# A change to a kernel

A Trainium2 kernel in Tile for eight cores. Each change is traced through the code before it is run; then its result is given, and at the end why.

## The inputs

From the reference program:

~~~python
D_MODEL = 1024
BATCH = 1
SEQ = 512
DEPTH = 1
CHUNK = 64
Q_BLOCK = 128
N_MEM = 256
EPS = 1e-6
GLA_HEADS = 4
GLA_DK = D_MODEL // 16
GLA_DV = D_MODEL // 8
GLA_LOWRANK = 16
GLA_TAU = 16.0
FOX_HEADS = 8
FOX_DH = D_MODEL // 16
MEM_HEADS = 4
MEM_DH = D_MODEL // 8
D_FF = 4 * D_MODEL
N_BRANCH = 3
GLA_K = GLA_HEADS * GLA_DK
GLA_V = GLA_HEADS * GLA_DV
FOX_W = FOX_HEADS * FOX_DH
MEM_W = MEM_HEADS * MEM_DH
PROJ_SIZES = (GLA_K, GLA_K, GLA_V, GLA_V, GLA_LOWRANK, FOX_W, FOX_W, FOX_W, FOX_HEADS, MEM_W, N_BRANCH * D_MODEL)
D_IN = 2 * GLA_K + 2 * GLA_V + GLA_LOWRANK + 3 * FOX_W + FOX_HEADS + MEM_W + N_BRANCH * D_MODEL
kernel_name = "hybrid_gla_fox_memory_gated_block"
_drawn_inputs = setup_float32
def setup_float32(seed: int = 0) -> dict:
    key = jax.random.key(0)
    ks = jax.random.split(key, 20)
    f32 = jnp.float32
    def nrm(k, shape, fan_in):
        return jax.random.normal(k, shape, f32) * (fan_in ** -0.5)
    def gain(k, shape):
        return 1.0 + 0.02 * jax.random.normal(k, shape, f32)
    L = DEPTH
    return {
        "x": jax.random.normal(ks[0], (BATCH, SEQ, D_MODEL), f32),
        "mem": jax.random.normal(ks[1], (BATCH, N_MEM, D_MODEL), f32),
        "g_mix": gain(ks[2], (L, D_MODEL)),
        "w_in": nrm(ks[3], (L, D_MODEL, D_IN), D_MODEL),
        "w_alpha_up": nrm(ks[4], (L, GLA_LOWRANK, GLA_K), GLA_LOWRANK),
        "b_alpha": 0.02 * jax.random.normal(ks[5], (L, GLA_K), f32),
        "b_forget": jax.random.uniform(ks[6], (L, FOX_HEADS), f32, 1.0, 5.0),
        "g_gla_head": gain(ks[7], (L, GLA_HEADS, GLA_DV)),
        "g_mem": gain(ks[8], (L, D_MODEL)),
        "w_mem_kv": nrm(ks[9], (L, D_MODEL, 2 * MEM_W), D_MODEL),
        "w_gla_o": nrm(ks[10], (L, GLA_V, D_MODEL), GLA_V),
        "w_fox_o": nrm(ks[11], (L, FOX_W, D_MODEL), FOX_W),
        "w_mem_o": nrm(ks[12], (L, MEM_W, D_MODEL), MEM_W),
        "w_out": nrm(ks[13], (L, D_MODEL, D_MODEL), D_MODEL),
        "g_ffn": gain(ks[14], (L, D_MODEL)),
        "w_ff1": nrm(ks[15], (L, D_MODEL, D_FF), D_MODEL),
        "w_ff2": nrm(ks[16], (L, D_FF, D_MODEL), D_FF),
        "g_final": gain(ks[17], (D_MODEL,)),
    }
def setup_float32(seed=0):
    import zlib
    import numpy as np
    out = dict(_drawn_inputs(seed))
    spreads = {}
    factors = {'g_mix': 3.76,
     'b_alpha': 8.0,
     'g_gla_head': 23.076,
     'g_mem': 8.0,
     'g_ffn': 11.998,
     'g_final': 8.231}
    for name, (base, spread) in spreads.items():
        noise = np.random.default_rng([zlib.crc32(name.encode()), seed]).standard_normal(out[name].shape)
        drawn = base * np.exp(spread * noise) if base else spread * noise
        out[name] = __import__('jax').numpy.asarray(drawn.astype(out[name].dtype))
    for name, factor in factors.items():
        out[name] = (out[name] * factor).astype(out[name].dtype)
    return out
def setup_inputs():
    return {k: jnp.asarray(v).astype(jnp.bfloat16) for k, v in setup_float32(0).items()}
~~~

## The kernel

This version passes the check below. Parts that the changes do not touch are left out, as marked.

~~~python
import numpy as np
import ml_dtypes
import concourse.bass as bass
from concourse import mybir
GROUPS = [list(range(8))]
# ... lines 6 to 46 stand in the diff
        self.psum = {}
        self.bias = 0
        self.tune = TUNE
    def add(self, eng, dur, r, w, fn, alloc=None, dma=0, late=740, at=0):
        self.ops.append(dict(eng=eng, dur=dur, r=r.split(), w=w.split(), fn=fn, alloc=alloc or {}, dma=dma, late=late, at=at, bias=self.bias))
    def schedule(self, engines, arrive, banks=8):
        ops = self.ops
        n = len(ops)
        writers, users, preds = {}, {}, [set() for _ in ops]
# ... lines 56 to 61 left out
        for i, o in enumerate(ops):
# ... lines 63 to 67 left out
            for k in o["r"]:
                if k in bank_users:
                    bank_users[k].add(i)
        for k, ws in writers.items():
            if k.startswith("junk"):
                continue
            if len(ws) > 1:
                raise KeyError("two writers " + k)
        succ = [[] for _ in ops]
        for i in range(n):
            preds[i].discard(i)
# ... lines 79 to 85 stand in the diff
                return ops[a]["dma"] + ops[a]["late"]
            if ops[a]["eng"] == "T":
                return 30 if ops[b]["eng"] == "T" else 200
            return 127 if ops[a]["eng"] == ops[b]["eng"] else 145
        tail = [0] * n
        seen, topo = [len(p) for p in preds], [i for i in range(n) if not preds[i]]
        for i in topo:
            for j in succ[i]:
                seen[j] -= 1
                if seen[j] == 0:
                    topo.append(j)
        if len(topo) != n:
            raise ValueError("cycle")
# ... lines 99 to 109 stand in the diff
        while ready:
            best = None
            for e in engines:
                cand = []
                for i, t in ready.items():
                    if e not in ops[i]["eng"]:
                        continue
                    s = max(t, free[e])
                    need = len(ops[i]["alloc"])
# ... lines 119 to 129 left out
                if len(ops[i]["eng"]) == 2:
                    oth = "AV"["VA".index(e)]
                    if max(ready[i], free[oth]) + dur(ops[i], oth) < f:
                        s, f = s + 1, f
                        key = (max(s, max(ready[i], free[oth])) + 1, -tail[i], i, e, s)
                        if best is None or key < best:
                            best = key
                        continue
                key = (s, -tail[i], i, e, s)
                if best is None or key < best:
                    best = key
            if best is None:
                raise ValueError("banks")
# ... lines 143 to 148 stand in the diff
                dmaq = q + o["dma"]
                fin[i] = dmaq + o["late"] - o["dma"] - o["late"]
            else:
# ... lines 152 to 158 stand in the diff
                if k in left:
# ... lines 160 to 165 stand in the diff
                npred[j] -= 1
                if npred[j] == 0:
                    ready[j] = max([fin[p] + lat(p, j) for p in preds[j]] + [arrive.get(k, 0) for k in ops[j]["r"]] + [ops[j]["at"]])
        if len(order) != n:
            raise ValueError("unscheduled")
        self.span = max(fin.values())
        return sorted(order), bank_of
    def emit(self, engines, pool, arrive):
        for o in self.ops:
            o["bias"] += self.tune.get(o["w"][0], 0)
        order, bank_of = self.schedule("AVGTS", arrive)
        for s, _, i, e in order:
            o = self.ops[i]
            for k, (shape, dt) in o["alloc"].items():
                self.psum[k] = pool.tile(shape, dt, name=f"b{bank_of[k]}", tag=f"b{bank_of[k]}", bufs=1)
# ... lines 181 to 186 stand in the diff
        "g_gla_head": (None, HEAD, "hbm"),
        "w_gla_o": (None, None, ALL),
        "w_fox_o": (None, None, ALL),
        "w_mem_o": (None, None, ALL),
        "w_out": (None, None, ALL),
        "g_ffn": (None, ALL),
        "w_ff1": (None, None, ALL),
        "w_ff2": (None, ALL, None),
    }
def kernel(tc, ins, outs):
    nc = tc.nc
    bf = mybir.dt.bfloat16
# ... lines 199 to 201 left out
    OP = mybir.AluOpType
    AX = mybir.AxisListType
    out = outs[0]
    V, A, G, T, S = nc.vector, nc.scalar, nc.gpsimd, nc.tensor, nc.sync
# ... lines 206 to 216 left out
    t_cbf = nc.inline_tensor(np.concatenate([cm, sel, mL, mU, bo], 1).astype(ml_dtypes.bfloat16), name="cbf")
    ET = mybir.EngineType
    H2 = range(2)
    AGP = "R p f -> S p R f"
    with tc.sbuf_pool(name="sb", bufs=1) as P, tc.psum_pool(name="ps", bufs=1) as PP:
        def sb(shape, dt, name):
            return P.tile(shape, dt, name=name)
        def sbh(shape, dt, name, n=2):
            return [sb(shape, dt, f"{name}{h}") for h in range(n)]
        ev_g = sbh([128, 8, 256], bf, "ev_g")
        ev_mm = sbh([128, 8, 128], bf, "ev_mm")
        ev_m = sbh([128, 8, 256], bf, "ev_m")
# ... lines 229 to 238 stand in the diff
            BH = 8000
            op = plan.add
            B = plan.psum
            def xch(r, w, dma, dst, src, **kw):
                def go(e):
                    sm = sems.pop(0)
                    inc = cc.remote_dma_broadcast_einops(dst, src, remote_sem=sm, **kw)
                    cc.wait_inc(sm, inc, acquire=[dst])
                op("G", 60, r, w, go, dma=dma)
            def cp(e, out_, in_):
                if e is A:
                    A.copy(out_, in_)
                else:
                    e.tensor_copy(out_, in_)
            def mulc(e, out_, in_, col):
                if e is A:
                    A.mul(out_, in_, col)
                else:
                    e.tensor_scalar(out_, in_, col, None, OP.mult)
            def ad(n, extra=0):
# ... lines 259 to 265 stand in the diff
            w_up = sb([32, 2, 64], bf, "w_up")
            bfg = sb([1, 1], bf, "bfg")
            gf8 = sb([8, 128], bf, "gf8")
            w_gf = sb([128, 8, 128], bf, "w_gf")
            w_gqk = sb([128, 8, 2, 64], bf, "w_gqk")
            w_fqk = sb([128, 8, 2, 64], bf, "w_fqk")
            w_v = sb([128, 8, 3, 64], bf, "w_v")
# ... lines 273 to 283 stand in the diff
            V.memset(half[:], -0.5)
            wz = sb([128, 512], bf, "wz")
            V.memset(wz[:], 0.0)
            epsc = sb([128, 1], f32, "epsc")
            V.memset(epsc[:], EPS)
            V.memset(gm8[:], 0.0)
            V.memset(w_gf[:], 0.0)
            dmy = sb([1, 4], f32, "dmy")
            A.dma_start(out=gm8[0:8, :], in_=ins["g_mix"][0].rearrange("(k p) -> k p", p=128))
            A.dma_start(out=gm8[17:18, 0:64], in_=ins["g_gla_head"][0])
# ... lines 294 to 303 stand in the diff
            G.dma_start(out=gf8[:], in_=ins["g_final"].rearrange("(k p) -> k p", p=128))
            pid = nc.partition_id()
            hid = pid // 2
            win = ins["w_in"][0].rearrange("(k p) f -> p k f", p=128)
            S.dma_start(out=w_gf[:, :, 0:16], in_=win[:, :, 1536:1552])
            S.dma_start(out=w_gf[:, :, 32:33], in_=win[:, :, bass.ds(pid + 3088, 1)])
            S.dma_start(out=w_gf[:, :, 64:128], in_=win[:, :, bass.ds(pid * 64 + 1024, 64)])
            for j in range(2):
# ... lines 312 to 336 stand in the diff
            nF = sb([128, 512], f32, "nF")
            spf = sb([128, 512], f32, "spf")
            one_r = sb([128, 256], f32, "one_r")
            cmul = sb([128, 256], f32, "cmul")
            qT = sb([128, 512], bf, "qT")
            kT = sb([128, 512], bf, "kT")
# ... lines 343 to 347 left out
            def consts_q(e):
                G.memset(qT[64:128, :], 0.0)
                G.memset(qT[64:65, :], 1.0)
                G.memset(qT[96:97, :], 1.0)
            op("V", 75, "", "onesb", lambda e: V.memset(ones_bf[:], 1.0), at=600)
            op("V", 280, "", "onec", lambda e: V.memset(one_r[64:65, :], 1.0), at=600)
            op("V", 300, "", "cmulc", consts_c, at=600)
            op("G", 1400, "", "qc", consts_q, at=3100)
# ... lines 356 to 370 stand in the diff
            ggs = sb([64, 512], bf, "ggs")
            tgg = sb([64, 512], bf, "tgg")
            sgT = sb([64, 512], bf, "sgT")
            spl, cs, E, EI = (sbh([128, 256], f32, n) for n in ("spl", "cs", "E", "EI"))
            KA = sb([64, 512], bf, "KA")
            QA = sb([64, 512], bf, "QA")
# ... lines 377 to 391 left out
            mk = sb([128, 256], bf, "mk")
# ... lines 393 to 413 left out
            ry2 = sbh([128, 1], f32, "ry2", 4)
            jk = sbh([128, 128], f32, "jk", 4)
            yo = sbh([128, 128], bf, "yo", 4)
            gfin = sb([128, 128], f32, "gfin")
            bones = sb([128, 128], f32, "bones")
            ident2 = sb([128, 128], bf, "ident2")
            par = T.partition_id() % 2
            sc = 128.0 ** -0.5
            def hs(h):
                return slice(h * 256, (h + 1) * 256)
            def ts_(i):
                return slice(i * 128, (i + 1) * 128)
            op("T", 40, "ident gm8", "gps", lambda e: T.transpose(B["gps"][:], gm8[:], ident[0:32, 0:32]), alloc={"gps": ([128, 32], bf)})
            def gcolf(e):
# ... lines 428 to 471 stand in the diff
                V.tensor_copy(w_up[0:17, 1, :], w_up[0:17, 0, :])
            op("V", 160, "wup", "wup2 nbf", small)
            SPK = "spl0 spl1 spf0 spf1"
            for h in H2:
                plan.bias = BH
                proj(f"gf{h}", "w_gf", lambda k: w_gf[:, k, :], h)
                op("AV", (265, 331), f"gf{h} gac", f"ga{h}", lambda e, h=h: cp(e, ga_sb[0:16, hs(h)], B[f"gf{h}"][0:16, :]))
                op("AV", (265, 331), f"gf{h}", f"ggs{h}", lambda e, h=h: cp(e, ggs[:, hs(h)], B[f"gf{h}"][64:128, :]))
                op("A", 358, f"gf{h} nbf", f"spf{h}", lambda e, h=h: A.activation(
                    spf[64:65, hs(h)], B[f"gf{h}"][32:33, :], AF.Softplus, scale=-1.0, bias=nbf[32:33, :]))
                op("T", 131, f"ga{h} wup2", f"z{h}", lambda e, h=h: T.matmul(
                    B[f"z{h}"][:], w_up[0:17].rearrange("p a b -> p (a b)"), ga_sb[0:17, hs(h)], start=True, stop=True),
                   alloc={f"z{h}": ([128, 256], f32)})
                op("A", 264, f"z{h}", f"spl{h}", lambda e, h=h: A.activation(spl[h][:], B[f"z{h}"][:], AF.Softplus, scale=-1.0))
                op("V", 582, f"spl{h} cmulc", f"cs{h}", lambda e, h=h: V.tensor_tensor_scan(cs[h][:], cmul[:], spl[h][:], 0.0, OP.mult, OP.add))
                op("V", 610, f"spf{h} onec" + (" nF0" if h else ""), f"nF{h}", lambda e, h=h: V.tensor_tensor_scan(
                    nF[64:65, hs(h)], one_r[64:65, :], spf[64:65, hs(h)], nF[64:65, 255:256] if h else 0.0, OP.mult, OP.add))
            plan.bias = BH
            op("A", 1380, SPK, "expset", lambda e: A.activation(dmy[:, 1:2], half[0:1, 0:1], AF.Exp))
            for h in H2:
# ... lines 492 to 500 left out
                op("V", 335, f"nF{h} hi{h} kc", f"lo{h}", lambda e, h=h: V.tensor_tensor(
                    kT[96:97, hs(h)], nF[64:65, hs(h)], kT[64:65, hs(h)], OP.subtract))
                op("V", 335, f"qk{h} EI{h}", f"KA{h}", lambda e, h=h: V.tensor_tensor(
                    KA[:, hs(h)], B[f"qk{h}"][64:128, :], EI[h][64:128, :], OP.mult))
                op("V", 335, f"qk{h} E{h}", f"QA{h}", lambda e, h=h: V.scalar_tensor_tensor(
                    QA[:, hs(h)], B[f"qk{h}"][0:64, :], 0.125, E[h][0:64, :], OP.mult, OP.mult))
                op("V", 335, f"qk{h} EI{h}", f"QB{h}", lambda e, h=h: V.scalar_tensor_tensor(
                    QB[64:128, hs(h)], B[f"qk{h}"][0:64, :], 0.125, EI[h][0:64, :], OP.mult, OP.mult))
                op("V", 335, f"qk{h} E{h}", f"KB{h}", lambda e, h=h: V.tensor_tensor(
                    KB[64:128, hs(h)], B[f"qk{h}"][64:128, :], E[h][64:128, :], OP.mult))
                op("A", 307, f"ggs{h} expset", f"tgg{h}", lambda e, h=h: A.activation(tgg[:, hs(h)], ggs[:, hs(h)], AF.Tanh, scale=0.5))
                op("G", 445, f"tgg{h} gcol", f"sga{h}", lambda e, h=h: G.tensor_scalar(
                    sgT[:, hs(h)], tgg[:, hs(h)], 1.0, ghalf[0:64, 17:18], OP.add, OP.mult))
                op("G", 625, f"sga{h} ggs{h}", f"sgT{h}", lambda e, h=h: G.tensor_tensor(sgT[:, hs(h)], sgT[:, hs(h)], ggs[:, hs(h)], OP.mult))
                for b in H2:
# ... lines 516 to 523 stand in the diff
                def kdf(e, h=h):
                    for b in H2:
                        T.transpose(B[f"kd{h}"][:, b, :], KA[:, ts_(2 * h + b)], ident[0:64, 0:64])
                op("T", 70, f"KA{h} ident", f"kd{h}", kdf, alloc={f"kd{h}": ([128, 2, 64], bf)})
                op("AV", (160, 200), f"kd{h}", f"kdn{h}", lambda e, h=h: cp(e, kdn[:, 2 * h:2 * h + 2, :], B[f"kd{h}"][:]))
                def acf(e, h=h):
                    for b in H2:
                        T.matmul(B[f"ac{h}"][:, b, :], KA[:, ts_(2 * h + b)], QA[:, ts_(2 * h + b)], start=True, stop=True)
                        T.matmul(B[f"aa{h}"][:, b, :], KB[64:128, ts_(2 * h + b)], QB[64:128, ts_(2 * h + b)], start=True, stop=True)
                op("T", 140, f"KA{h} QA{h} KB{h} QB{h}", f"ac{h} aa{h}", acf,
                   alloc={f"ac{h}": ([128, 2, 128], f32), f"aa{h}": ([128, 2, 128], f32)})
# ... lines 535 to 544 left out
                op("T", 140, f"kdn{h} v{2 * h} v{2 * h + 1}", f"kv{h}0 kv{h}1", kvf,
                   alloc={f"kv{h}0": ([64, 2, 128], f32), f"kv{h}1": ([64, 2, 128], f32)})
                for n in range(4 * h, min(4 * h + 4, 7)):
                    def el(m):
                        return E[m // 4][0:64, m % 4 * 64 + 63:m % 4 * 64 + 64]
                    def chf(e, n=n, h=h, el=el):
                        src = B[f"kv{h}{n % 2}"][:, n // 2 % 2, :]
# ... lines 552 to 557 left out
                for b in H2:
# ... lines 559 to 567 left out
                    op("T", 200, f"at{h} au{h} QA{h} v{i} " + " ".join(f"S{n - 1}" for n in (2 * i, 2 * i + 1) if n), f"o{i}", of_,
                       alloc={f"o{i}": ([128, 128], f32)})
                    op("A", 251, f"o{i}", f"sso{i} junkA", lambda e, i=i: A.activation(
                        junk[:, 0:128], B[f"o{i}"][:], AF.Square, scale=128.0 ** -0.5, accum_out=sso[:, i:i + 1]))
                    op("V", 69, f"sso{i}", f"soe{i}", lambda e, i=i: V.tensor_scalar(sso[:, i:i + 1], sso[:, i:i + 1], EPS, None, OP.add))
                    op("G", 505, f"soe{i}", f"ro{i}", lambda e, i=i: G.tensor_tensor(ro[:, i:i + 1], sso[:, i:i + 1], half[:, 0:1], OP.pow))
# ... lines 574 to 579 left out
                op("V", 202, f"og{h} sgT{h}", f"fgx{h}b", lambda e, h=h: V.tensor_tensor(
                    fgx[h][64:128, :], B[f"og{h}"][:].rearrange("p a b -> p (a b)"), sgT[:, hs(h)], OP.mult))
            for i in range(4):
# ... lines 583 to 591 left out
                op("V", vd(w), f"s{i}", f"fm{i}", lambda e, i=i, c=c: V.tensor_reduce(fm[:, c], B[f"s{i}"][:], AX.X, OP.max, negate=True))
# ... lines 593 to 595 left out
                op("V", 130 + w // 4, f"pe{i} fi{i}", f"pf{i}", lambda e, i=i, c=c: V.tensor_scalar(pf[i][:], pf[i][:], fi[:, c], None, OP.mult))
# ... lines 597 to 604 left out
                op("T", 66 * (i + 1), f"ptf{i} " + " ".join(f"v{j}" for j in range(i + 1)), f"of{i}", fvf, alloc={f"of{i}": ([64, 128], f32)})
                op("AV", (160, 198), f"of{i}", f"fgx{h}a{i % 2}", lambda e, i=i, h=h: cp(e, fgx[h][0:64, i % 2 * 128:i % 2 * 128 + 128], B[f"of{i}"][:]))
            for h in H2:
                plan.bias = BH * (1 - h)
                xch(f"fgx{h}a0 fgx{h}a1 fgx{h}b", f"ev_g{h}", 1456, ev_g[h][:], fgx[h][:], repeat=AGP)
            w2s = ins["w_ff2"][0].rearrange("(r p) f -> p r f", p=128)
            op("V", 60, "ev_mm1", "lw2", lambda e: V.memset(w2[0:1, 0:4:2, 0:1], 0.0))
            for j in H2:
                op("S", 60, "lw2", f"w2{j}", lambda e, j=j: S.dma_start(out=w2[:, 2 * j:2 * j + 2, :], in_=w2s[:, 2 * j:2 * j + 2, :]), dma=1590, late=1300)
# ... lines 614 to 634 stand in the diff
                   alloc={f"ms{h}": ([128, 256], f32)})
                op("V", 331, f"ms{h}", f"mx{h}", lambda e, h=h, c=c: V.tensor_reduce(mm[:, c], B[f"ms{h}"][:], AX.X, OP.max, negate=True))
                op("V", 69, f"mx{h}", f"mm{h}", lambda e, c=c: V.tensor_scalar(mm[:, c], mm[:, c], sc, None, OP.mult))
                op("A", 451, f"ms{h} mm{h} expset", f"me{h} mr{h}", lambda e, h=h, c=c: A.activation(
                    pm[h][:], B[f"ms{h}"][:], AF.Exp, bias=mm[:, c], scale=sc, accum_out=mr[:, c]))
                op("V", 75, f"mr{h}", f"mi{h}", lambda e, c=c: V.reciprocal(mi[:, c], mr[:, c]))
                op("V", 196, f"me{h} mi{h}", f"pm{h}", lambda e, h=h, c=c: V.tensor_scalar(pm[h][:], pm[h][:], mi[:, c], None, OP.mult))
# ... lines 642 to 668 left out
                    op("V", 335, f"{y}{h} tga{j}{h}", f"mg{a}{h}", lambda e, a=a, y=y, j=j, h=h: V.scalar_tensor_tensor(
                        mg[a][h][:], tga[j][h][:], 1.0, B[f"{y}{h}"][:], OP.add, OP.mult))
                op("V", 202, f"mg0{h} mg1{h}", f"mgs{h}", lambda e, h=h: V.tensor_tensor(mg[0][h][:], mg[0][h][:], mg[1][h][:], OP.add))
                op("V", 202, f"mgs{h} mg2{h}", f"mgt{h}", lambda e, h=h: V.tensor_tensor(mg[0][h][:], mg[0][h][:], mg[2][h][:], OP.add))
# ... lines 673 to 676 left out
            def latec(e):
                V.tensor_copy(gfin[:], B["gfp"][:])
                V.tensor_copy(bones[:], bo_b)
                V.tensor_scalar(ident2[:], ident, 2.0, None, OP.mult)
            op("T", 70, "consts gf8", "gfp", lambda e: T.matmul(B["gfp"][:], selg[0:8, :], gf8[:], start=True, stop=True), alloc={"gfp": ([128, 128], f32)})
            op("V", 450, "gfp consts ident", "gfin bones ident2", latec)
            for h in H2:
                plan.bias = BH * (1 - h)
                def hpf(e, h=h):
# ... lines 686 to 694 stand in the diff
                op("A", 264, f"h{h}", f"sqh{h}", lambda e, h=h: A.activation(sqh[h][:], B[f"h{h}"][:], AF.Square, scale=0.5))
                def hsf(e, h=h):
                    for i in H2:
                        T.matmul(B[f"hs{h}"][:, i:i + 1], sqh[h][:, ts_(i)], ones_bf[:, 0:1], start=True, stop=True)
                op("T", 60, f"sqh{h} onesb", f"hs{h}", hsf, alloc={f"hs{h}": ([128, 2], f32)})
                op("V", 67, f"hs{h}", f"hss{h}", lambda e, h=h: V.tensor_copy(hss[h][:], B[f"hs{h}"][:]))
                xch(f"hss{h}", f"ev_ss{h}", 23, ev_ss[h][:], hss[h][:], repeat=AGP)
                def hnf(e, h=h):
                    for i in H2:
                        T.transpose(B[f"hn{h}"][:, i, :], hT[h][:, ts_(i)], ident)
                op("T", 140, f"hT{h}", f"hn{h}", hnf, alloc={f"hn{h}": ([128, 2, 128], bf)})
                op("AV", (265, 198), f"hn{h}", f"hns{h}", lambda e, h=h: cp(e, hn[h][:], B[f"hn{h}"][:]))
                xch(f"hns{h}", f"hres{h}", 182, hres[h][:], hn[h][:], rearrange="R (S a) t f -> S (R a) t f")
                sl = slice(2 * h, 2 * h + 2)
                def rrf(e, h=h, sl=sl):
                    V.tensor_reduce(r2[:, sl], ev_ss[h][:].rearrange("p r t -> p t r"), AX.X, OP.add)
# ... lines 711 to 720 stand in the diff
                    nm = f"f{h}{j}"
                    def f1(e, h=h, j=j, nm=nm):
                        for r in range(8):
                            T.matmul(B[nm][:], w1[:, r, ts_(j)], ev_h[h][:, r, :], start=r == 0, stop=r == 7)
                    op("T", 1050, f"ev_h{h} w10 w11", nm, f1, alloc={nm: ([128, 256], f32)})
                    op("A", 264, nm, f"rl{h}{j}", lambda e, h=h, j=j, nm=nm: A.activation(rl[4 * h + j][:], B[nm][:], AF.Relu))
                    op("V", 202, f"rl{h}{j}", f"hd{h}{j}", lambda e, h=h, j=j: V.tensor_tensor(
                        hd[:, j, hs(h)], rl[4 * h + j][:], rl[4 * h + j][:], OP.mult))
                for t in (2 * h, 2 * h + 1):
                    plan.bias = BH * (1 - h) + 2500 * (1 - t % 2)
                    for c in H2:
                        nm = f"p{t}{c}"
# ... lines 733 to 749 left out
                    op("T", 594, f"ev_p{t} hres{h}", f"y{t}", fsu, alloc={f"y{t}": ([128, 128], f32)})
                    op("A", 251, f"y{t}", f"ssy{t}", lambda e, t=t: A.activation(jk[t][:], B[f"y{t}"][:], AF.Square, scale=1.0 / 32, accum_out=ssy[t][:]))
                    op("T", 140, f"ssy{t} bones", f"tot{t}", lambda e, t=t: T.matmul(B[f"tot{t}"][:], bones[:], ssy[t][:], start=True, stop=True),
                       alloc={f"tot{t}": ([128, 1], f32)})
                    op("A", 200, f"tot{t} sqset", f"ry{t}", lambda e, t=t: A.activation(ry[t][:], B[f"tot{t}"][:], AF.Sqrt, bias=epsc[:]))
                    op("V", 75, f"ry{t}", f"rz{t}", lambda e, t=t: V.reciprocal(ry2[t][:], ry[t][:]))
                    op("V", 263, f"y{t} rz{t} gfin", f"yo{t}", lambda e, t=t: V.scalar_tensor_tensor(
                        yo[t][:], B[f"y{t}"][:], ry2[t][:], gfin[:], OP.mult, OP.mult))
# ... lines 758 to 763 stand in the diff
~~~

## The check

Each version is built for the chip and then run in the instruction-level simulator with its race detector on. The run must end, and the outputs must be finite and agree with the reference within bounds. A version can fail by a data race, a semaphore race, a deadlock, NaN or inf, wrong values, a read of memory that it has not written, or a refusal by the build. The simulator fills memory that was never written with NaN and refuses most reads of bytes that still belong to an earlier tile. Tile gives a tile its slot at its first write; tiles of one tag take their slots in the order in which the code first writes them, while other ready work may be reordered; a deadlock over slots is found when the kernel is built. The race detector takes semaphore waits and drains, with what follows from them, as order. Queue order serves between TensorE's matmuls and transposes, except in the row-tile case below; on another engine it does not order a compute instruction's write after an earlier compute instruction's read, whatever the distance. It also counts as data races, when nothing orders them, two engines on one PSUM bank and 32-partition quadrant, reads included; two matmuls from different row tiles of one tiling mode into one bank and quadrant; and two Pool instructions in which different Q7 cores both read or both write the same 16 partitions, the cores being counted from each operand's start partition. A wait on an engine's compute instruction covers its earlier compute instructions. Most reads of SBUF or PSUM bytes last written under another tensor's name are refused, padding included.

## Change 1, to the kernel above

~~~diff
--- before.py
+++ after.py
@@ -6,41 +6,7 @@
 EPS = 1e-6
 ALL = ("core_a", "core_b", "hbm")
 HEAD = ("core_a", "core_b")
-TUNE = {
-    "rl03": -904, "spl0": -4109, "z1": -495, "QA1": -5749, "y1": -23317, "QA0": 13753, "mvp1": 11258, "qk1": -3002, "se0": 29440, "KA1":
-    -2768, "tp30": -3721, "p01": -20516, "fin0": -1793, "mg01": -247, "h0": -12798, "hi1": 13148, "hres1": -11122, "warm0": 735, "of1":
-    7487, "kv10": 23675, "g11": -12276, "warm6": 31174, "hn0": -10094, "ev_g1": -14383, "mqp1": 19335, "pf2": -5162, "S6": 10612, "o2":
-    13143, "E0": 11662, "yf0": -2758, "ry2": -3804, "fgx0a1": -9515, "pt1_1": -11833, "rl12": 11923, "T0": -10121, "S0": 8012, "mo1": 764,
-    "g10": -2095, "g20": -1765, "ym0": -2960, "mg00": 6043, "g21": -8731, "T5": 2549, "fm0": 14332, "tp50": 6100, "s1": -4605, "rz0": -2522,
-    "rx1": -11701, "QB1": -6237, "se2": 16021, "me0": -9964, "ro3": -1868, "hd03": -7276, "ogn0": 8107, "ss0": 26963, "yo1": -4062, "spf0":
-    -2671, "spf1": -3091, "y0": -15205, "wup2": -1406, "u10": 5639, "tp41": 6190, "ac0": 1940, "hd00": 13099, "hs0": -1644, "ev_p1": -12950,
-    "cs1": -85, "rz3": -380, "hd11": -4624, "ggs1": -7131, "EI1": -6746, "gfp": -3236, "rx3": 11716, "cmulc": 161, "pt0_2": -3560, "mk":
-    -3054, "mqp0": 5935, "tp31": 3508, "mt1": -1429, "dg1": 7520, "tga00": -12062, "ev_p3": 3184, "v1": 748, "ptf3": 6384, "p10": -10898,
-    "S1": 14258, "u11": 8144, "mo0": 781, "kv00": -1270, "o3": -3940, "mt0": 13688, "mi1": -4041, "pt1_2": -8346, "soe0": 6073, "f10":
-    -2540, "vp3": 1344, "KB0": -7103, "tgg0": -24351, "ym1": 556, "tp10": 5436, "ss3": -2197, "rl13": 20580, "tot2": 17065, "pe1": 1993,
-    "tp51": 12867, "y3": -4861, "ga1": 2705, "hi0": 3802, "fin3": 7118, "fgx0a0": -565, "rx4": -4280, "rl00": 5821, "og0": 2356, "pf1":
-    -1041, "ms0": 4248, "fin1": -12375, "s2": -192, "tp40": 2574, "w21": 1770, "ptf1": 2837, "pm0": 6498, "ro1": 2653, "fi2": 4537, "hss0":
-    -20215, "rz2": 1346, "o1": -691, "ptf2": -7774, "om0": 596, "me1": -10821, "tga20": -5939, "yo0": 7173, "m00": 16013, "fin2": 2474,
-    "nF1": -525, "kT0": 236, "hn1": -9261, "hd01": -2288, "f12": 2218, "gfin": -9191, "hres0": -3788, "se3": 13170, "KA0": 5158, "T2": 4187,
-    "dg2": 4759, "ss4": -6873, "kd0": -2164, "tga11": 8605, "f13": 1173, "hd13": 1312, "atc": 10829, "nF0": -4486, "kd1": 4505, "gps": 1133,
-    "rx0": 11739, "ogn3": 4570, "og1": 5764, "out2": 4757, "onec": 11782, "ssy3": -1912, "yo3": -4511, "pt3": -25, "w20": 1561, "u21":
-    10703, "p30": 6559, "pt3_0": 3517, "qT1": 7392, "mq1": -1282, "T1": 13424, "S3": -3811, "o0": 327, "u31": 1923, "se4": 5966, "mv1":
-    7574, "pe2": -2413, "T6": 4702, "ev_mm1": -3100, "ssy1": 2519, "p20": 5127, "y2": 2692, "ssy2": 7753, "hg1": 837, "warm1": -6867, "kc":
-    15377, "hd10": -1788, "warm8": 6576, "se5": -5388, "warm": 11691, "dg5": -4084, "m11": -1527, "gf0": -1847, "ggs0": -4, "z0": -387,
-    "cs0": -4, "pe3": 2394, "at1": 1375, "au1": -673, "T4": -1950, "soe2": 1374, "ogn2": 413, "s3": 209, "fm3": 45, "pf3": 209, "ev_g0":
-    415, "mvp0": 2548, "pt2": -1624, "hd02": 5983, "m10": 1834, "qc": 7379, "pt2_0": 3289, "yo2": 3390, "spl1": 10, "expset": -497, "sso0":
-    -766, "hd12": 5289, "mq0": 15963, "tgg1": -497, "f11": -6140, "mx0": -5437, "mi0": 4888, "ev_ss0": 5894, "fgx0b": 1599, "sga0": 110,
-    "ro2": 949, "vp1": 6267, "E1": 232, "fq1": 232, "sso2": -218, "m01": -467, "ga0": -3353, "dg4": -243, "mg21": -1356, "mgs1": -2576,
-    "mgt1": -945, "KB1": 243, "sgT1": -35, "vp2": -35, "mg10": -875, "tot0": -1242, "ss2": 10006, "tp20": 6422, "dg3": 6901, "ev_p2": -8295,
-    "rl01": 3956, "of0": 1908, "h1": -2282, "rz1": -13310, "ms1": -290, "kdn0": 289, "f00": 7828, "om1": -782, "out1": -3938, "f01": 5463,
-    "f03": 2589, "yf1": -1449, "ev_h0": -891, "rl10": -4847, "rl11": -1792, "tot1": -6344, "pt3_2": 292, "tot3": 9, "ry3": 12234, "S4":
-    -13053, "warm3": -13340, "warm5": 5831, "warm7": 4902, "pt1": -3250, "of3": -2282, "mgt0": 127, "hns0": 529, "r20": 529, "hT1": -10887,
-    "u00": 3955, "T3": -4618, "tp21": 1866, "ev_mm0": 5251, "of2": 1639, "pt0_1": -2669, "ev_p0": -2112, "out0": -2399, "pt1_0": 7977,
-    "mkp": -471, "se1": 5922, "tga10": -95, "u01": 7024, "ss1": 7024, "ry1": -1163, "rx5": 894, "ogn1": 8221, "pt0_0": -681, "sqh0": 264,
-    "sqh1": 264, "hs1": 264, "hns1": 264, "ssy0": -1748, "ry0": -1748, "pe0": -2192, "fm2": -608, "out3": -4032, "tp00": 10556, "pt3_1":
-    1897, "p21": 410, "pt2_1": -1035, "pt2_2": -1035, "lw2": -380, "ptm0": -523, "mm0": 1561, "sga1": 629, "ev_m0": 228, "g01": -316,
-    "tga01": -316, "mg11": -316, "sqset": -316, "ev_h1": -325, "f02": -1190, "rl02": -1190, "dg0": 95, "rx2": 6889, "u20": 6889
-}
+TUNE = {}
 class Plan:
     def __init__(self):
         self.ops = []
@@ -79,7 +45,7 @@
             for p in preds[i]:
                 succ[p].append(i)
         def dur(o, e=None):
-            d = o["dur"] + (90 if o["eng"] == "T" and o["dur"] < 700 else 25 if o["eng"] == "T" else 0) if not isinstance(o["dur"], tuple) else o["dur"]
+            d = o["dur"] + 0 if not isinstance(o["dur"], tuple) else o["dur"]
             return d if not isinstance(d, tuple) else (min(d) if e is None else d["AV".index(e)])
         def lat(a, b):
             if ops[a]["dma"]:
@@ -99,11 +65,13 @@
         for i in reversed(topo):
             tail[i] = dur(ops[i]) + max([tail[j] + lat(i, j) for j in succ[i]], default=ops[i]["dma"])
         tail = [t + o["bias"] for t, o in zip(tail, ops)]
+        waited = {e: -1 for e in engines}
+        breader = [None] * banks
         free = {e: 0 for e in engines}
         dmaq = 0
         bank_free = [0] * banks
         bank_of, left = {}, {k: len(u) for k, u in bank_users.items()}
-        fin, start = {}, {}
+        fin, start, eng_of = {}, {}, {}
         ready = {i: max([arrive.get(k, 0) for k in ops[i]["r"]] + [ops[i]["at"]]) for i in range(n) if not preds[i]}
         npred = [len(p) for p in preds]
         order = []
@@ -143,6 +111,19 @@
             _, _, i, e, s = best
             o = ops[i]
             f = s + dur(o, e)
+            if e == "T":
+                deps = [p for p in preds[i] if ops[p]["eng"] != "T"]
+                taken = sorted(range(banks), key=lambda x: (bank_free[x] > s, bank_free[x]))[:len(o["alloc"])]
+                deps += [breader[b] for b in taken if breader[b] is not None]
+                sync = False
+                for p in deps:
+                    q = "D%d" % p if ops[p]["dma"] else eng_of[p]
+                    if waited.get(q, -1) < fin[p]:
+                        waited[q] = fin[p]
+                        sync = True
+                if sync:
+                    f += 109
+            eng_of[i] = e
             free[e] = f
             if o["dma"]:
                 q = max(dmaq, f + 100)
@@ -152,7 +133,7 @@
                 fin[i] = f
             start[i] = s
             for k in o["alloc"]:
-                b = min(range(banks), key=lambda x: (bank_free[x] > s, -bank_free[x] if bank_free[x] <= s else bank_free[x]))
+                b = min(range(banks), key=lambda x: (bank_free[x] > s, bank_free[x]))
                 bank_of[k] = b
                 bank_free[b] = 1e9 if left[k] else f
             for k in o["r"]:
@@ -160,6 +141,7 @@
                     left[k] -= 1
                     if left[k] == 0:
                         bank_free[bank_of[k]] = f + 80
+                        breader[bank_of[k]] = i
             del ready[i]
             order.append((s, len(order), i, e))
             for j in succ[i]:
@@ -181,6 +163,8 @@
             o["fn"](engines[e])
 def input_shard_spec():
     return {
+        "x": (None, ALL, None),
+        "mem": (None, ALL, None),
         "w_alpha_up": (None, None, HEAD),
         "b_alpha": (None, HEAD),
         "b_forget": (None, ALL),
@@ -229,10 +213,13 @@
         ev_h = sbh([128, 8, 256], bf, "ev_h")
         ev_ss = sbh([128, 8, 2], f32, "ev_ss")
         hres = sbh([128, 2, 128], bf, "hres")
+        ev_u = sbh([128, 8, 4, 64], bf, "ev_u")
+        ev_mt = sb([128, 8, 8, 32], bf, "ev_mt")
+        ev_x = sb([64, 8, 128], bf, "ev_x")
         ev_p = sbh([128, 8, 128], bf, "ev_p", 4)
         fin = sbh([128, 1024], bf, "fin", 4)
-        shared = [e[:] for e in ev_g + ev_mm + ev_m + ev_h + ev_ss + hres + ev_p + fin]
-        with tc.collective(replica_groups=GROUPS, shared_outs=shared, sems=20) as cc, \
+        shared = [e[:] for e in ev_g + ev_mm + ev_m + ev_h + ev_ss + hres + ev_p + fin + ev_u + [ev_mt, ev_x]]
+        with tc.collective(replica_groups=GROUPS, shared_outs=shared, sems=24) as cc, \
                 tc.manual_schedule(engines={ET.PE, ET.Activation, ET.DVE, ET.Pool, ET.SP}):
             sems = list(cc.sems)
             plan = Plan()
@@ -259,7 +246,7 @@
                 return int(52 + 0.832 * n + extra)
             def vd(n):
                 return int(62 + 1.05 * n)
-            x_sb = sb([128, 4, 1024], bf, "x_sb")
+            xm = sb([96, 1024], bf, "xm")
             gm8 = sb([32, 128], bf, "gm8")
             identt = sb([128, 128], bf, "identt")
             consts = sb([128, 5 * 128], bf, "consts")
@@ -273,11 +260,9 @@
             w_mq = sb([128, 8, 128], bf, "w_mq")
             w_mkv = sb([128, 8, 2, 128], bf, "w_mkv")
             w_gt = sb([128, 8, 3, 128], bf, "w_gt")
-            mem_sb = sb([128, 2, 1024], bf, "mem_sb")
             w_go = sb([128, 8, 128], bf, "w_go")
             w_mo = sb([128, 4, 128], bf, "w_mo")
             w_o = sb([128, 8, 128], bf, "w_o")
-            x_own = sb([128, 4, 128], bf, "x_own")
             w1 = sb([128, 8, 512], bf, "w1")
             w2 = sb([128, 4, 1024], bf, "w2")
             half = sb([128, 4], f32, "half")
@@ -294,10 +279,9 @@
             A.dma_start(out=w_up[0:16, 0, :], in_=ins["w_alpha_up"][0])
             A.dma_start(out=w_up[16:17, 0, :], in_=ins["b_alpha"][:, :])
             A.activation(dmy[:, 0:1], half[0:1, 0:1], AF.Softplus)
-            S.dma_start(out=x_sb[:, 0, :], in_=ins["x"][0, 0:128, :])
+            S.dma_start(out=xm[0:64, :], in_=ins["x"][0])
+            S.dma_start(out=xm[64:96, :], in_=ins["mem"][0])
             S.dma_start(out=identt[:], in_=t_eye[:, :])
-            for i in range(1, 4):
-                S.dma_start(out=x_sb[:, i, :], in_=ins["x"][0, i * 128:(i + 1) * 128, :])
             G.dma_start(out=gm8[8:16, :], in_=ins["g_mem"][0].rearrange("(k p) -> k p", p=128))
             G.dma_start(out=gm8[16:17, :], in_=ins["g_ffn"][:, :])
             G.dma_start(out=bfg[:], in_=ins["b_forget"][:, :])
@@ -312,25 +296,6 @@
                 S.dma_start(out=w_gqk[:, :, j, :], in_=win[:, :, bass.ds(hid * 64 + j * 256, 64)])
             for j in range(2):
                 S.dma_start(out=w_fqk[:, :, j, :], in_=win[:, :, bass.ds(pid * 64 + 1552 + j * 512, 64)])
-            S.dma_start(out=mem_sb[:], in_=ins["mem"][0].rearrange("(i p) f -> p i f", p=128))
-            S.dma_start(out=w_v[:, :, 0, :], in_=win[:, :, bass.ds(pid * 64 + 2576, 64)])
-            S.dma_start(out=w_v[:, :, 1, :], in_=win[:, :, bass.ds((pid + 1 - (pid % 2) * 2) * 64 + 512, 64)])
-            S.dma_start(out=w_v[:, :, 2, :], in_=win[:, :, bass.ds(pid * 64 + 512, 64)])
-            S.dma_start(out=consts[:], in_=t_cbf[:, :])
-            wm = ins["w_mem_kv"][0].rearrange("(k p) f -> p k f", p=128)
-            for j in range(2):
-                S.dma_start(out=w_mkv[:, :, j, :], in_=wm[:, :, bass.ds(hid * 128 + j * 512, 128)])
-            S.dma_start(out=w_mq[:], in_=win[:, :, bass.ds(hid * 128 + 3096, 128)])
-            for j in (1, 0, 2):
-                S.dma_start(out=w_gt[:, :, j, :], in_=win[:, :, bass.ds(pid * 128 + 3608 + j * 1024, 128)])
-            S.dma_start(out=w_go[0:64], in_=ins["w_fox_o"][0].rearrange("(r p) f -> p r f", p=64))
-            S.dma_start(out=w_go[64:128], in_=ins["w_gla_o"][0].rearrange("(r p) f -> p r f", p=64))
-            S.dma_start(out=w_mo[:], in_=ins["w_mem_o"][0].rearrange("(r p) f -> p r f", p=128))
-            S.dma_start(out=w_o[:], in_=ins["w_out"][0].rearrange("(r p) f -> p r f", p=128))
-            S.dma_start(out=x_own[:], in_=ins["x"][0].rearrange("(i p) f -> p i f", p=128)[:, :, bass.ds(pid * 128, 128)])
-            w1s = ins["w_ff1"][0].rearrange("(r p) f -> p r f", p=128)
-            for j in range(2):
-                S.dma_start(out=w1[:, 4 * j:4 * j + 4, :], in_=w1s[:, 4 * j:4 * j + 4, :])
             ident = identt[:]
             cmk, selg, mskL, mskU, bo_b = (consts[:, i * 128:(i + 1) * 128] for i in range(5))
             ones_bf = sb([128, 64], bf, "ones_bf")
@@ -356,15 +321,15 @@
             op("G", 460, "", "kc", lambda e: G.memset(kT[64:128, :], 0.0), at=600)
             op("V", 541, "", "gac", lambda e: V.memset(ga_sb[:], 1.0), at=600)
             op("G", 460, "", "atc", lambda e: G.memset(attnT[:], 0.0), at=600)
-            op("T", 4000, "", "warm", lambda e: [T.matmul(B["warm"][:], wz[:, 0:128], wz[:], start=True, stop=True) for _ in range(10)],
+            op("T", 3300, "", "warm", lambda e: [T.matmul(B["warm"][:], wz[:, 0:128], wz[:], start=True, stop=True) for _ in range(8)],
                alloc={"warm": ([128, 512], f32)}, at=500)
-            uT = sb([128, 8, 512], bf, "uT")
-            mT = sb([128, 8, 256], bf, "mT")
             ssx = sb([128, 8], f32, "ssx")
             rx = sb([128, 8], f32, "rx")
             junk = sb([128, 1024], bf, "junk")
             junk2 = sb([128, 1024], bf, "junk2")
-            dgs = sbh([128, 128], bf, "dg", 6)
+            dg = sb([96, 96], bf, "dg")
+            un = sbh([128, 4, 64], bf, "un")
+            mn = sb([128, 8, 32], bf, "mn")
             gcol = sb([128, 32], f32, "gcol")
             ghalf = sb([128, 32], f32, "ghalf")
             nbf = sb([64, 1], f32, "nbf")
@@ -428,44 +393,56 @@
                 V.tensor_copy(gcol[:], B["gps"][:])
                 V.tensor_scalar(ghalf[:], gcol[:], 0.5, None, OP.mult)
             op("V", 310, "gps", "gcol", gcolf)
-            def stats(src, key, col, eng):
-                c = slice(col, col + 1)
-                def sq(e):
-                    if e is A:
-                        A.activation(junk[:], src, AF.Square, scale=1.0 / 32, accum_out=ssx[:, c])
-                    else:
-                        V.scalar_tensor_tensor(junk2[:], src, 1.0 / 1024, src, OP.mult, OP.mult, accum_out=ssx[:, c])
-                op(eng, 1040 if eng == "A" else 1135, key, f"ss{col} junk{eng}", sq)
-                op("V", 69, f"ss{col}", f"se{col}", lambda e: V.tensor_scalar(ssx[:, c], ssx[:, c], EPS, None, OP.add))
-                op("G", 505, f"se{col}", f"rx{col}", lambda e: G.tensor_tensor(rx[:, c], ssx[:, c], half[:, 0:1], OP.pow))
-                op("AV", (290, 163), f"rx{col} ident", f"dg{col}", lambda e: mulc(e, dgs[col][:], ident, rx[:, c]))
-            def trans(src, key, i, col, dst, dkey, goff):
-                for q in H2:
-                    nm = f"tp{col}{q}"
-                    def mmf(e, q=q, nm=nm):
-                        for k in range(4):
-                            T.matmul(B[nm][:, k, :], src[:, (4 * q + k) * 128:(4 * q + k + 1) * 128], dgs[col][:], start=True, stop=True)
-                    op("T", 270, f"{key} dg{col}", nm, mmf, alloc={nm: ([128, 4, 128], f32)})
-                    def ev(e, q=q, nm=nm):
-                        if e is V:
-                            V.tensor_tensor(dst[:, 4 * q:4 * q + 4, ts_(i)], B[nm][:],
-                                            gcol[:, goff + 4 * q:goff + 4 * q + 4].unsqueeze(2).to_broadcast([128, 4, 128]), OP.mult)
-                        else:
-                            for k in range(4):
-                                A.mul(dst[:, 4 * q + k, ts_(i)], B[nm][:, k, :], gcol[:, goff + 4 * q + k:goff + 4 * q + k + 1])
-                    op("AV", (1010, 602), f"{nm} gcol", f"{dkey}{i}{q}", ev)
-            for i in range(4):
-                stats(x_sb[:, i, :], f"x{i}", i, "AV"[(i + 1) % 2])
-                trans(x_sb[:, i, :], f"x{i}", i, i, uT, "u", 0)
-            for i in H2:
-                stats(mem_sb[:, i, :], "mem", 4 + i, "AV"[i])
-                trans(mem_sb[:, i, :], "mem", i, 4 + i, mT, "m", 8)
-            UK = ["u00 u01 u10 u11", "u20 u21 u30 u31"]
-            MK = "m00 m01 m10 m11"
+            op("V", 600, "x", "ss0", lambda e: V.scalar_tensor_tensor(
+                junk2[0:96, 0:512], xm[:, 0:512], 1.0 / 1024, xm[:, 0:512], OP.mult, OP.mult, accum_out=ssx[0:96, 0:1]))
+            op("A", 600, "x", "ss1", lambda e: A.activation(
+                junk[0:96, 0:512], xm[:, 512:1024], AF.Square, scale=1.0 / 32, accum_out=ssx[0:96, 1:2]))
+            op("V", 70, "ss0 ss1", "se", lambda e: V.scalar_tensor_tensor(
+                ssx[0:96, 2:3], ssx[0:96, 0:1], EPS, ssx[0:96, 1:2], OP.add, OP.add))
+            op("G", 505, "se", "rx", lambda e: G.tensor_tensor(rx[0:96, 0:1], ssx[0:96, 2:3], half[0:96, 0:1], OP.pow))
+            op("V", 140, "rx ident", "dg", lambda e: V.tensor_scalar(dg[:], ident[0:96, 0:96], rx[0:96, 0:1], None, OP.mult))
+            for q in H2:
+                def tpf(e, q=q):
+                    for k in range(4):
+                        T.matmul(B[f"tp{q}"][:, k, :], xm[:, (4 * q + k) * 128:(4 * q + k + 1) * 128], dg[:], start=True, stop=True)
+                op("T", 210, "x dg", f"tp{q}", tpf, alloc={f"tp{q}": ([128, 4, 96], f32)})
+                op("V", 331, f"tp{q} gcol", f"un{q}", lambda e, q=q: V.tensor_tensor(
+                    un[q][:], B[f"tp{q}"][:, :, 0:64], gcol[:, 4 * q:4 * q + 4].unsqueeze(2).to_broadcast([128, 4, 64]), OP.mult))
+                op("V", 200, f"tp{q} gcol", f"mn{q}", lambda e, q=q: V.tensor_tensor(
+                    mn[:, 4 * q:4 * q + 4, :], B[f"tp{q}"][:, :, 64:96], gcol[:, 8 + 4 * q:12 + 4 * q].unsqueeze(2).to_broadcast([128, 4, 32]), OP.mult))
+                xch(f"un{q}", f"ev_u{q}", 1456, ev_u[q][:].rearrange("p r k t -> p r (k t)"), un[q][:].rearrange("p k t -> p (k t)"), repeat=AGP)
+            op("V", 20, "un0 un1", "lv", lambda e: V.memset(w_v[0:1, 0, :, 0:1], 0.0))
+            plan.bias = 50000
+            def late_loads(e):
+                S.dma_start(out=w_v[:, :, 0, :], in_=win[:, :, bass.ds(pid * 64 + 2576, 64)])
+                S.dma_start(out=w_v[:, :, 1, :], in_=win[:, :, bass.ds((pid + 1 - (pid % 2) * 2) * 64 + 512, 64)])
+                S.dma_start(out=w_v[:, :, 2, :], in_=win[:, :, bass.ds(pid * 64 + 512, 64)])
+                S.dma_start(out=consts[:], in_=t_cbf[:, :])
+                wm = ins["w_mem_kv"][0].rearrange("(k p) f -> p k f", p=128)
+                for j in range(2):
+                    S.dma_start(out=w_mkv[:, :, j, :], in_=wm[:, :, bass.ds(hid * 128 + j * 512, 128)])
+                S.dma_start(out=w_mq[:], in_=win[:, :, bass.ds(hid * 128 + 3096, 128)])
+                for j in (1, 0, 2):
+                    S.dma_start(out=w_gt[:, :, j, :], in_=win[:, :, bass.ds(pid * 128 + 3608 + j * 1024, 128)])
+                S.dma_start(out=w_go[0:64], in_=ins["w_fox_o"][0].rearrange("(r p) f -> p r f", p=64))
+                S.dma_start(out=w_go[64:128], in_=ins["w_gla_o"][0].rearrange("(r p) f -> p r f", p=64))
+                S.dma_start(out=w_mo[:], in_=ins["w_mem_o"][0].rearrange("(r p) f -> p r f", p=128))
+                S.dma_start(out=w_o[:], in_=ins["w_out"][0].rearrange("(r p) f -> p r f", p=128))
+                w1s = ins["w_ff1"][0].rearrange("(r p) f -> p r f", p=128)
+                for j in range(2):
+                    S.dma_start(out=w1[:, 4 * j:4 * j + 4, :], in_=w1s[:, 4 * j:4 * j + 4, :])
+            op("S", 300, "lv", "late", late_loads)
+            plan.bias = 0
+            xch("mn0 mn1 late", "ev_mt", 1456, ev_mt[:].rearrange("p r k t -> p r (k t)"), mn[:].rearrange("p k t -> p (k t)"), repeat=AGP)
+            xch("x ev_u1", "ev_x", 364, ev_x[:], xm[0:64, :], rearrange="R p (S f) -> S p R f")
+            UK = ["ev_u0 ev_u1", "ev_u0 ev_u1"]
+            MK = "ev_mt"
+            def uv(k, a, n):
+                return ev_u[k // 4][:, a:a + n, k % 4, :]
             def proj(nm, wkey, w, h, rows=128):
                 def f(e):
                     for k in range(8):
-                        T.matmul(B[nm][:], w(k), uT[:, k, hs(h)], start=k == 0, stop=k == 7)
+                        T.matmul(B[nm][:].rearrange("p (r t) -> p r t", r=4), w(k), uv(k, 4 * h, 4), start=k == 0, stop=k == 7)
                 op("T", 1050, f"{UK[h]} {wkey}", nm, f, alloc={nm: ([128, 256], f32)})
             def small(e):
                 V.tensor_scalar(nbf[32:33, :], bfg[:], -1.0, None, OP.mult)
@@ -516,8 +493,8 @@
                     i = 2 * h + b
                     def vvf(e, i=i):
                         for k in range(8):
-                            T.matmul(B[f"vp{i}"][:], uT[:, k, ts_(i)], w_v[:, k].rearrange("p a b -> p (a b)"), start=k == 0, stop=k == 7)
-                    op("T", 790, f"u{i}0 u{i}1 w_v", f"vp{i}", vvf, alloc={f"vp{i}": ([128, 192], f32)})
+                            T.matmul(B[f"vp{i}"][:], uv(k, 2 * i, 2), w_v[:, k].rearrange("p a b -> p (a b)"), start=k == 0, stop=k == 7)
+                    op("T", 790, f"ev_u0 ev_u1 w_v", f"vp{i}", vvf, alloc={f"vp{i}": ([128, 192], f32)})
                     op("AV", (212, 262), f"vp{i}", f"v{i}", lambda e, i=i: cp(e, vall[:, i, :], B[f"vp{i}"][:]))
             for h in H2:
                 plan.bias = BH * (1 - h)
@@ -614,21 +591,22 @@
             plan.bias = BH
             def mkf(e):
                 for k in range(8):
-                    T.matmul(B["mkp"][:], w_mkv[:, k, 0, :], mT[:, k, :], start=k == 0, stop=k == 7)
+                    T.matmul(B["mkp"][:].rearrange("p (r t) -> p r t", r=8), w_mkv[:, k, 0, :], ev_mt[:, :, k, :], start=k == 0, stop=k == 7)
             op("T", 1050, f"{MK} w_mkv", "mkp", mkf, alloc={"mkp": ([128, 256], f32)})
             op("AV", (265, 331), "mkp", "mk", lambda e: cp(e, mk[:], B["mkp"][:]))
             for i in H2:
                 def mvf(e, i=i):
                     for k in range(8):
-                        T.matmul(B[f"mvp{i}"][:], mT[:, k, ts_(i)], w_mkv[:, k, 1, :], start=k == 0, stop=k == 7)
-                op("T", 530, f"m{i}0 m{i}1 w_mkv", f"mvp{i}", mvf, alloc={f"mvp{i}": ([128, 128], f32)})
+                        T.matmul(B[f"mvp{i}"][:], ev_mt[:, 4 * i:4 * i + 4, k, :], w_mkv[:, k, 1, :], start=k == 0, stop=k == 7)
+                op("T", 530, f"{MK} w_mkv", f"mvp{i}", mvf, alloc={f"mvp{i}": ([128, 128], f32)})
                 op("AV", (160, 198), f"mvp{i}", f"mv{i}", lambda e, i=i: cp(e, mv[:, i, :], B[f"mvp{i}"][:]))
             for h in H2:
                 plan.bias = BH * (1 - h)
                 c = slice(h, h + 1)
                 def mqf(e, h=h):
                     for k in range(8):
-                        T.matmul(B[f"mqp{h}"][:], w_mq[:, k, :], uT[:, k, hs(h)][:, bass.ds(par * 128, 128)], start=k == 0, stop=k == 7)
+                        T.matmul(B[f"mqp{h}"][:].rearrange("p (r t) -> p r t", r=2), w_mq[:, k, :],
+                                 ev_u[k // 4][:, 4 * h:4 * h + 4, k % 4, :][:, bass.ds(par * 2, 2), :], start=k == 0, stop=k == 7)
                 op("T", 700, f"{UK[h]} w_mq", f"mqp{h}", mqf, alloc={f"mqp{h}": ([128, 128], f32)})
                 op("AV", (160, 198), f"mqp{h}", f"mq{h}", lambda e, h=h: cp(e, mq[h][:], B[f"mqp{h}"][:]))
                 op("T", 131, f"mq{h} mk", f"ms{h}", lambda e, h=h: T.matmul(B[f"ms{h}"][:], mq[h][:], mk[:], start=True, stop=True),
@@ -686,9 +664,9 @@
                     p = B[f"h{h}"]
                     for r in range(8):
                         T.matmul(p[:], w_o[:, r, :], ev_m[h][:, r, :], start=r == 0, stop=False, skip_group_check=True)
-                    for i in H2:
-                        T.matmul(p[:, ts_(i)], x_own[:, 2 * h + i, :], ident2[:], start=False, stop=True, skip_group_check=True)
-                op("T", 1180, f"ev_m{h} w_o x_own ident2", f"h{h}", hpf, alloc={f"h{h}": ([128, 256], f32)})
+                    for i in range(4):
+                        T.matmul(p[:, i * 64:(i + 1) * 64], ev_x[:, 4 * h + i, :], ident2[0:64, 0:64], start=False, stop=True, skip_group_check=True)
+                op("T", 1180, f"ev_m{h} w_o ev_x ident2", f"h{h}", hpf, alloc={f"h{h}": ([128, 256], f32)})
                 op("A", 358, f"h{h} gcol", f"hg{h}", lambda e, h=h: A.mul(hg[h][:], B[f"h{h}"][:], ghalf[:, 16:17]))
                 xch(f"hg{h}", f"ev_h{h}", 1456, ev_h[h][:], hg[h][:], repeat=AGP)
                 op("V", 331, f"h{h}", f"hT{h}", lambda e, h=h: V.tensor_scalar(hT[h][:], B[f"h{h}"][:], 0.5, None, OP.mult))
@@ -711,10 +689,6 @@
                     V.tensor_scalar(r2[:, sl], r2[:, sl], 1.0 / 1024, EPS, OP.mult, OP.add)
                     V.reciprocal(r2[:, sl], r2[:, sl])
                 op("V", 490, f"ev_ss{h}", f"r2{h}", rrf)
-            plan.bias = -200000
-            for i, k in enumerate(("mgt0", "mgt0", "mgt0", "h0", "h0", "h0", "h0", "h1", "h1")):
-                op("T", 430, k, f"warm{i}", lambda e, i=i: [T.matmul(B[f"warm{i}"][:], wz[:, 0:128], wz[:], start=True, stop=True) for _ in range(2)],
-                   alloc={f"warm{i}": ([128, 512], f32)})
             for h in H2:
                 plan.bias = BH * (1 - h)
                 for j in range(4):
@@ -758,6 +732,6 @@
                     xch(f"yo{t}", f"fin{t}", 728, fin[t][:], yo[t][:], repeat="R (g a) f -> S (R a) (g f)", sizes={"g": 8})
                     op("S", 60, f"fin{t}", f"out{t}", lambda e, t=t: S.dma_start(out=out[0, t * 128:(t + 1) * 128, :], in_=fin[t][:]), dma=761, late=1300)
             plan.emit({"A": A, "V": V, "G": G, "T": T, "S": S}, PP, dict(
-                x0=4000, ident=4400, gm8=4500, x1=5260, x2=6050, x3=6850, w_gf=8900, wup=4500, w_gqk=10400, w_fqk=11850, mem=13400,
-                w_v=15600, consts=16100, w_mkv=19000, w_mq=20400, w_gt1=21900, w_gt0=23300, w_gt2=24800, w_go=26300, w_mo=27000,
-                w_o=28500, x_own=29200, gf8=8000, w10=30800, w11=32400))
+                x=3600, ident=3900, gm8=4500, w_gf=5500, wup=4500, w_gqk=7000, w_fqk=8500, gf8=8000,
+                w_v=13000, consts=13500, w_mkv=16400, w_mq=17900, w_gt1=19300, w_gt0=20800, w_gt2=22200, w_go=23700, w_mo=24400,
+                w_o=25900, w10=27500, w11=29000))
~~~

### Trace

1. Hunks in order.
- `TUNE = {}`; `dur` loses its T surcharge.
- The scheduler gains `waited`, `breader`, `eng_of` and a 109 ns T sync term; the bank choice becomes least recently freed.
- `x` and `mem` become sharded over `ALL`.
- New shared tiles `ev_u` (2), `ev_mt`, `ev_x`; `sems` goes 20 to 24.
- `x_sb`, `mem_sb`, `x_own`, `uT`, `mT`, `dgs` go; `xm` [96,1024], `un`, `mn`, `dg` come.
- Weight loads move into the planned op `late`; the warm loops shrink or go.
- Norm, transpose, `proj`, `vvf`, `mkf`, `mvf`, `mqf`, `hpf` get new operands; the arrival table changes.

2. Scheduler state. Can `eng_of[p]` be missing? `deps` holds preds of `i`, which are scheduled earlier, and `eng_of[i] = e` runs for every scheduled op. `breader[b]` is set to an `i` that already has its entry. The bank key `(bank_free[x] > s, bank_free[x])` still prefers banks freed by `s`, and `bank_free = f + 80` of the last reader. A bank with `bank_free <= s` therefore had its reader start before `s`, so `sorted(order)` writes that reader first, and Tile's tag order for `b{n}` holds. The bank-admission lines (119 to 129) are left out; the added sync term raises `f`, never lowers `s`. No cycle shows in the printed lines.

3. Semaphores. Each `xch` does one `sems.pop(0)`. Unchanged count: `ev_g` 2, `ev_mm` 2, `ev_m` 2, `ev_h` 2, `ev_ss` 2, `hres` 2, `ev_p` 4, `fin` 4 = 20. New: `ev_u0`, `ev_u1`, `ev_mt`, `ev_x` = 4. The total of 24 equals `sems=24`, so each exchange keeps its own semaphore. Every core emits the same plan, so G waits fall in the same order everywhere, and each send comes before its own wait. `ev_u0` needs only V's `un0`, nothing behind a G wait.

4. Shards. x has 512/8 = 64 rows per core, mem 256/8 = 32. `xm[0:64, :]` and `xm[64:96, :]` fill all 96 partitions. `b_forget` under `ALL` is already paired with column `pid + 3088`, which indicates that shard index equals `pid`.

5. Statistics. `ss0` sums x²/1024 over columns 0 to 511, `ss1` sums (x/32)² over 512 to 1023. `se` is (ss0 + EPS) + ss1 into column 2; `rx` raises it to `half` = -0.5 into 96 rows. `dg` is ident times `rx`. Each column of `ssx` read has a writer. The two V inputs of `se` both start at partition 0, so the quadrant hazard is absent. The two engines write different junk tiles.

6. Transpose. For q=0, k=0: lhsT `xm[:, 0:128]` (K=96, M=128), rhs `dg` [96,96], output [128,96]. For q=1, k=3, columns 896 to 1023. The tile takes 4*96*4 = 1536 bytes, one bank. Four `start=True` matmuls share that bank: does a later clear lose an earlier result? The Trainium skill's PSUM page says that `first_mm` clears bits, not data, and nothing accumulates here, so each strip survives. `un{q}` takes columns 0:64 times gcol 4q..4q+3, `mn` takes 64:96 times gcol 8+4q..; gm8 rows 0 to 7 are g_mix and 8 to 15 g_mem. Only one input of each V op is PSUM.

7. Exchange shapes. `un{q}` flattened is [128,256]; `ev_u[q]` viewed as "p r (k t)" is [128,8,256], the same shape as `ev_g` and `fgx` with the same `AGP`. `ev_mt` is likewise 8 by (8*32 = 256). `ev_x`: source [64,1024], "R p (S f) -> S p R f" gives [64,8,128] with f=128, so core S gets its columns S*128.. of every row block. All four are in `shared`. No core writes these tiles locally or a second time, so a fast peer cannot overwrite data being read.

8. Late loads: can a reader of `w_v` be written in the program before its DMA? The readers carry keys such as `w_v`, with no direct edge from `late`; `arrive` times hold them back. `late` needs `lv`, which needs `un0 un1`. Estimate: x 3600; ss ends 4200; se about 4415; rx from 4560 to 5065; dg ends about 5350; tp1 ends a little over 6000; un1 ends near 6700 to 7000; `late` starts around 7000 to 7300. `w_v` arrives at 13000, `consts` at 13500, `w11` at 29000. The order by `s` puts `late` thousands of ns ahead.

9. A second form of the same question: an op using `consts` without naming its key. `cmulc` has `at=600` and no reads, and the body of `consts_c` is left out; the old model had `consts` arriving at 16100, so a read there would contradict that timing, but the lines are unseen. The printed `gfp` and `latec` ops name `consts`. GLA work follows `ev_u`, later than `late`. `gps` uses `ident`, loaded before the plan.

10. `lv` writes `w_v[0:1, 0, :, 0:1]`, three elements. Each of the three `w_v` DMAs overwrites one of them, and Tile orders each after the memset. Every byte of `w_v` comes from the loads.

11. Projections. `proj`, h=0: `uv(k, 0, 4)` is [128,4,64] from `ev_u[k // 4][:, 0:4, k % 4, :]`; k=0 uses tile 0 strip 0, k=4 tile 1 strip 0, k=7 tile 1 strip 3. Output is viewed as "p (r t)" with r=4, so token r*64+t lands in order; h=1 takes blocks 4 to 7. `mkf` moves [128,8,32] into 256 columns. `mqf` picks blocks 4h+2*par and the next, which are tokens 256h+128*par onward, the old `par * 128`; the bound 2+2 fits 4.

12. Stationary operands with two free dims: `vvf` uses `uv(k, 2 * i, 2)` = [128,2,64], `mvf` uses `ev_mt[:, 4i:4i+4, k, :]` = [128,4,32]. Both hold 128 columns and step by whole elements inside the partition. The SBUF page gives an operand dim 0 as partitions and later dims as element steps, up to a 4-D layout, so the access is encodable. Whether the builder wants a flat lhsT is not shown. Row order is tokens 128i.., matching `vall` and `mv`.

13. Residual. `hpf` first runs eight K=128 matmuls, `start=r == 0`, over all 256 columns, setting the bits. Then i=0..3: lhsT `ev_x[:, 4h+i, :]` (K=64, M=128), rhs `ident2[0:64, 0:64]`, into columns 64i..64i+63 with `start=False`, which adds 2x. Do they collide as row tiles? All four start at partition 0, so there is one row tile in that mode, and the K=128 ones are another tiling mode; TensorE queue order serves. The later scale of 0.5 restores x. `ident2` and `ev_x` are named in the reads.

14. Removed names. `mem`, `x_own`, `u..` and `m..` keys have no printed reader left. The removed `warm{i}` ops had junk outputs and no readers. SBUF: removed tiles total 27136 bytes per partition, additions about 18 KiB, so space shrinks.

15. Weighing: shapes, token order, semaphore count and load order all agree. The riskiest new access is the early emission of readers of the late weights, closed by `w_v=13000` against `late` near 7200. What remains is whether a two-dim lhsT is accepted, and the unseen bank admission under the new timings. The forecast is a pass, with build refusal the likeliest alternative.

Verdict before the run: it passes the check (chance of passing: 72 in 100).

### Result

The version was refused by the build.

~~~text
AssertionError: matmul: the stationary operand (lhsT) lowers to [[2048, 128], [256, 2], [1, 64]], which must be a [K, M] pattern with exactly one free dimension (got 3 dims including the partition dim); slice or rearrange lhsT so its free dims merge (the compiler back end: "RHS AP can only have one free dimension")
~~~

## Why change 1 failed

Another version passed the same check. Against the failing version:

~~~diff
--- before.py
+++ after.py
@@ -493,7 +493,9 @@
                     i = 2 * h + b
                     def vvf(e, i=i):
                         for k in range(8):
-                            T.matmul(B[f"vp{i}"][:], uv(k, 2 * i, 2), w_v[:, k].rearrange("p a b -> p (a b)"), start=k == 0, stop=k == 7)
+                            for a in H2:
+                                T.matmul(B[f"vp{i}"][a * 64:(a + 1) * 64, :], ev_u[k // 4][:, 2 * i + a, k % 4, :],
+                                         w_v[:, k].rearrange("p a b -> p (a b)"), start=k == 0, stop=k == 7, skip_group_check=True)
                     op("T", 790, f"ev_u0 ev_u1 w_v", f"vp{i}", vvf, alloc={f"vp{i}": ([128, 192], f32)})
                     op("AV", (212, 262), f"vp{i}", f"v{i}", lambda e, i=i: cp(e, vall[:, i, :], B[f"vp{i}"][:]))
             for h in H2:
@@ -597,7 +599,9 @@
             for i in H2:
                 def mvf(e, i=i):
                     for k in range(8):
-                        T.matmul(B[f"mvp{i}"][:], ev_mt[:, 4 * i:4 * i + 4, k, :], w_mkv[:, k, 1, :], start=k == 0, stop=k == 7)
+                        for a in range(4):
+                            T.matmul(B[f"mvp{i}"][a * 32:(a + 1) * 32, :], ev_mt[:, 4 * i + a, k, :], w_mkv[:, k, 1, :],
+                                     start=k == 0, stop=k == 7, skip_group_check=True)
                 op("T", 530, f"{MK} w_mkv", f"mvp{i}", mvf, alloc={f"mvp{i}": ([128, 128], f32)})
                 op("AV", (160, 198), f"mvp{i}", f"mv{i}", lambda e, i=i: cp(e, mv[:, i, :], B[f"mvp{i}"][:]))
             for h in H2:
~~~

The build stops on a matmul whose stationary operand has two free dims. The printed pattern `[[2048, 128], [256, 2], [1, 64]]` identifies it. `ev_u` is [128, 8, 4, 64], so one row is 8*4*64 = 2048 elements and one `r` block is 4*64 = 256. `uv(k, 2 * i, 2)` takes two blocks of 64 elements. That is the lhsT of `vvf`; which `i` or `k` raised it is not printed.

The two runs begin 256 elements apart but are 64 long, so they do not merge into one run of 128. The deciding rule, a [K, M] stationary pattern with exactly one free dimension, comes from the message. The `uv` operand in `proj` and the `ev_mt` operand in `mkf` are moving operands, and such two-free-dim reads stand in the passing version.

`mvf` breaks the same rule: `ev_mt[:, 4 * i:4 * i + 4, k, :]` lowers to four runs of 32, 256 apart. It would likely be refused next (not run).

The repair cures both. `ev_u[k // 4][:, 2 * i + a, k % 4, :]` is a single run of 64, written to partitions `a * 64:(a + 1) * 64`. `ev_mt[:, 4 * i + a, k, :]` is a single run of 32, written to `a * 32:(a + 1) * 32`. Each piece covers its own quadrants, so by the PSUM page one piece's `start` clears no bits of another.

On a chip. The build refuses this version, so no program exists and nothing reaches a chip.

The trace in hindsight. Step 12 reached the place and let it go. It wrote both patterns, [128,2,64] and [128,4,32], then took the SBUF page's general 4-D operand layout as proof that the access is encodable. That layout says what an operand can hold, not what the builder takes as lhsT. The step itself noted that "Whether the builder wants a flat lhsT is not shown", and step 15 still forecast a pass.

The printed code gave a hint. The old lhsT was `uT[:, k, ts_(i)]`, one run of 128, and every other printed stationary operand, the new one of `mvf` apart, is a single run or is flattened, as in `w_up[0:17].rearrange("p a b -> p (a b)")`. Computing 256 against 64 would have shown that the new one cannot be flattened.

Step 3 also erred: it ordered "G waits" and spoke of "nothing behind a G wait". `cc.wait_inc` without `block_collective` runs no instruction there; later accesses to the buffers in `acquire` wait. Its count of 24 semaphores holds.

To carry over. When a new buffer layout turns a matmul's lhsT into a strided block read, write out its [step, count] pairs and see whether the free dims merge into one; outside the DoubleRow modes the builder requires that of the stationary operand, while two free dims on the moving operand passed here.
